# A change to a kernel

A Trainium2 kernel in Tile. Each change is traced through the code before it is run; then its result is given, and at the end why.

## The inputs

From the reference program:

~~~python
D_MODEL = 1024
BATCH = 1
SEQ = 512
DEPTH = 1
M_HEADS = 4
M_V_DIM = 128
M_QK_DIM = 64
M_CHUNK = 64
A_HEADS = 8
A_HEAD_DIM = 64
WINDOWS = (128, 512, 2048)
DILATIONS = (1, 4, 16)
ROT_DIM = A_HEAD_DIM // 4
ROPE_THETA = 500000.0
MIX_WIDTH = M_HEADS * M_V_DIM + A_HEADS * A_HEAD_DIM
IN_SPLITS = (M_HEADS * M_QK_DIM, M_HEADS * M_QK_DIM, M_HEADS * M_V_DIM, M_HEADS * M_V_DIM,
             4 * M_HEADS, A_HEADS * A_HEAD_DIM, A_HEADS * A_HEAD_DIM, A_HEADS * A_HEAD_DIM)
IN_COLS = sum(IN_SPLITS)
D_FF = 2816
N_MOD = 9
HALF_STEP = 0.5
EPS = 1e-6
NEG_INF = -1e30
DEPTH_2 = 2
RMS_EPS = 1e-6
LN_EPS = 1e-5
MIX_WIDTH_2 = D_MODEL
POOL_WIDTH = MIX_WIDTH_2 // 2
POOL_WINDOWS = (2, 4, 8, 16)
POOL_GROUPS = len(POOL_WINDOWS)
POOL_GROUP_DIM = POOL_WIDTH // POOL_GROUPS
SSM_WIDTH = MIX_WIDTH_2 - POOL_WIDTH
SSM_GROUP_DIM = 16
SSM_GROUPS = SSM_WIDTH // SSM_GROUP_DIM
SSM_STATE = 64
DT_MIN = 0.001
DT_MAX = 0.1
CONV_CHANNELS = D_MODEL
CONV_KERNEL = 31
def setup_inputs(seed=0):
    out = dict(first_inputs(seed))
    for name, value in second_inputs(seed + 1).items():
        if name != "x":
            out[name + "_2"] = value
    return out
def setup_inputs(seed=0):
    import zlib
    import numpy as np
    out = dict(_drawn_inputs(seed))
    spreads = {}
    factors = {'g_ffn1': 8.0,
     'g_mix': 7.428,
     'g_q': 8.0,
     'g_k': 8.0,
     'g_mh': 64.0,
     'g_ffn2': 8.0,
     'pool_scale_2': 3.244,
     'ssm_log_dt_2': 19.77,
     'ssm_a_re_2': 64.0,
     'ssm_a_im_2': 19.319,
     'ssm_b_re_2': 30.32,
     'ssm_b_im_2': 29.632,
     'ssm_c_re_2': 30.032,
     'ssm_c_im_2': 30.176,
     'conv_b_2': 4.371,
     'conv_ln_g_2': 2.742,
     'conv_ln_b_2': 8.0}
    for name, (base, spread) in spreads.items():
        noise = np.random.default_rng([zlib.crc32(name.encode()), seed]).standard_normal(out[name].shape)
        drawn = base * np.exp(spread * noise) if base else spread * noise
        out[name] = __import__('jax').numpy.asarray(drawn.astype(out[name].dtype))
    for name, factor in factors.items():
        out[name] = (out[name] * factor).astype(out[name].dtype)
    return out
~~~

## The kernel

This version passes the check below. Parts that the changes do not touch are left out, as marked.

~~~python
import math
from contextlib import ExitStack, contextmanager
import numpy as np
import concourse.bass as bass
import concourse.tile as tile
from concourse import mybir
F32 = mybir.dt.float32
F32R = mybir.dt.float32r
BF16 = mybir.dt.bfloat16
I32 = mybir.dt.int32
AF = mybir.ActivationFunctionType
ALU = mybir.AluOpType
AX = mybir.AxisListType
PSUM = bass.MemoryType.PSUM
P = 128
S = 512
D = 1024
NB = D // P
FF = 2816
NF = FF // P
EPS = 1e-6
NEG = -1e30
HALF = {None: slice(0, S), 0: slice(0, S // 2), 1: slice(S // 2, S)}
TB = {None: range(4), 0: range(2), 1: range(2, 4)}
BUFS = {"t": 10, "h": 16}
GF = 26
WR, WS = 4, 6
WA = 4
FIRST = 3
FIRST_PRIO = 300
H_LATER = 100
TAIL1, TAIL2, TAIL3 = 2, 3, 3
class Ctx:
    def __init__(self, tc, stack):
        self.tc = tc
        self.nc = tc.nc
        pool = lambda name, **kw: stack.enter_context(tc.tile_pool(name=name, **kw))
# ... lines 38 to 41 left out
        self.raws = pool("raws", bufs=4, side="right")
        self.blk = pool("blk", bufs=1, side="right")
        self.sm = pool("sm", bufs=16, side="right")
        self.acc = pool("acc", bufs=4, space=PSUM)
# ... lines 46 to 49 left out
    def name(self, s):
        self.n += 1
        return f"{s}{self.n}"
    def b(self, dt=F32, tag="t"):
        return (self.act if tag == "h" else self.blk).tile([P, S], dt, tag=tag, name=self.name(tag), bufs=BUFS[tag])
    @contextmanager
    def region(self, name, side="right", ring=False):
        with ExitStack() as st:
            open_ = lambda n, sd: st.enter_context(self.tc.tile_pool(name=n, bufs=1, side=sd))
            if ring:
                self.rings.append(open_(name + "g", "left"))
            p = open_(name, side)
            self.regions.append(p)
            yield p
            self.regions.pop()
            if ring:
                self.rings.pop()
    @property
    def X(self):
        return self.regions[-1]
    def xb(self, tag, bufs, dt=F32, pool=None):
        if tag == "g":
            pool = self.rings[-1]
        return (pool or self.X).tile([P, S], dt, tag=tag, name=self.name(tag), bufs=bufs)
    def xc(self, shape, name, dt=F32, pool=None):
        return (pool or self.X).tile(shape, dt, tag=name, name=name, bufs=1)
    def small(self, n, dt=F32):
        assert n <= 64
        t = self.sm.tile([P, 64], dt, tag="s", name=self.name("s"))
        return t[:, :n]
    def c(self, shape, name, dt=F32):
        return self.const.tile(shape, dt, tag=name, name=name)
    def pacc(self):
        return self.acc.tile([P, 512], F32, tag="acc", name=self.name("pa"))
    def paux(self):
        return self.aux.tile([P, 512], F32, tag="aux", name=self.name("px"))
    @contextmanager
    def later(self, n):
        with self.tc.high_priority(offset=-n):
            yield
def split(g, hi, lo, src, eng=None):
    g.nc.scalar.activation(hi, src, AF.Copy)
    (eng or g.nc.vector).tensor_tensor(lo, src, hi.bitcast(F32), ALU.subtract)
def load_w(g, src, kk, cols):
    nc = g.nc
    raw = g.raws.tile([P, S], F32, tag="wr", name=g.name("wr"), bufs=WR)
    hi = g.w.tile([P, S], F32R, tag="wh", name=g.name("wh"), bufs=WS)
    lo = g.w.tile([P, S], F32R, tag="wl", name=g.name("wl"), bufs=WS)
    n = kk * cols
    v = lambda t: t[:, :n].rearrange("p (k n) -> p k n", k=kk)
    nc.sync.dma_start(v(raw), src)
    split(g, hi[:, :n], lo[:, :n], raw[:, :n])
    return v(hi), v(lo)
def mm3(g, out, lh, ll, rh, rl, start, stop):
    nc = g.nc
    nc.tensor.matmul(out, lhsT=lh, rhs=rh, start=start, stop=False)
    nc.tensor.matmul(out, lhsT=lh, rhs=rl, start=False, stop=False)
    nc.tensor.matmul(out, lhsT=ll, rhs=rh, start=False, stop=stop)
def kview(w, r0, kk, c0, cols):
    return w[r0:r0 + kk * P, c0:c0 + cols].rearrange("(k p) n -> p k n", p=P)
def load_cols(g, w, kk, c0, cols, r0=0):
    out = []
    step = S // cols
    for k in range(0, kk, step):
        n = min(step, kk - k)
        hi, lo = load_w(g, kview(w, r0 + k * P, n, c0, cols), n, cols)
        out += [(hi[:, j, :], lo[:, j, :]) for j in range(n)]
    return out
def gemm(g, out, wk, act, m=None):
    n = len(wk)
    for k in range(n):
        wh, wl = wk[k]
        ah, al = act[k]
        mm3(g, out, wh, wl, ah, al, k == 0, k == n - 1)
def timed(ap):
    return ap.rearrange("p (c j) -> p j c", j=4)
def phased(ap):
    return ap.rearrange("p (j c) -> p j c", j=4)
def flip_blocks(g, src):
    p = g.paux()
    for i in range(4):
        s = slice(i * P, (i + 1) * P)
        g.nc.tensor.transpose(p[:, s], src[i], g.ident[:])
    return p
class Feed:
    def __init__(self, g, w, cols, act, ahead=2):
        self.g, self.w, self.cols, self.act = g, w, list(cols), act
        self.ready = []
        self.ahead = ahead
    def load(self):
        while self.cols and len(self.ready) < self.ahead:
            self.ready.append(load_cols(self.g, self.w, len(self.act), self.cols.pop(0), P))
    def next(self):
        self.load()
        wk = self.ready.pop(0)
        p = self.g.pacc()
        gemm(self.g, p[:], wk, self.act)
        self.load()
        return p
def fm_gemm(g, w, c0, act, bank=None):
    wk = load_cols(g, w, len(act), c0, P)
    p = bank() if bank else g.pacc()
    gemm(g, p[:], wk, act)
    return p
def fm_group(g, w, cols, act, n=NB):
    ps = [g.pacc() if i < 4 else g.paux() for i in range(len(cols))]
    for k0 in range(0, n, 4):
        wks = [load_cols(g, w, min(4, n - k0), c0, P, r0=k0 * P) for c0 in cols]
        steps = [(k, i) for k in range(k0, min(k0 + 4, n)) for i in range(len(cols))]
        for k, i in steps:
            mm3(g, ps[i][:], *wks[i][k - k0], *act[k], k == 0, k == n - 1)
    return ps
def halves_out(g, w, blocks, rows, r0, acts, evac):
    wks = [load_cols(g, w, rows, m * P, P, r0=r0) for m in blocks]
    ps = [g.pacc() for _ in blocks]
    for h in range(2):
        for m, p, wk in zip(blocks, ps, wks):
            s = HALF[h]
            gemm(g, p[:, s], wk, [(hi[:, s], lo[:, s]) for hi, lo in acts])
            evac(m, p, h)
def halves_in(g, wks, nrm, bank):
    ps = [bank() for _ in wks]
    for h in range(2):
        act = nrm.acts(h)
        steps = [(k, i) for k in range(NB) for i in range(len(wks))]
        if h:
            steps.sort(key=lambda s: s[1])
        for k, i in steps:
            mm3(g, ps[i][:, HALF[h]], *wks[i][k], *act[k], k == 0, k == NB - 1)
    return ps
def rsqrt_small(g, out, v, n, V=None):
    nc = g.nc
    V = V or nc.vector
    s = g.small(n)
    nc.scalar.activation(s, v, AF.Sqrt)
    r = g.small(n)
    nc.vector.reciprocal(r, s)
    q = g.small(n)
    nc.vector.scalar_tensor_tensor(q, r, -0.5, r, op0=ALU.mult, op1=ALU.mult)
    V.tensor_tensor(q, q, v, ALU.mult)
    nc.vector.scalar_tensor_tensor(out, q, 1.5, r, op0=ALU.add, op1=ALU.mult)
class SumSq:
    def __init__(self, g):
        self.g = g
        self.t = None
    def add(self, t, scale=1.0, h=None):
        g, nc = self.g, self.g.nc
        s = HALF[h]
        q = g.b()
        nc.scalar.activation(q[:, s], t[:, s], AF.Square, scale=scale)
        if self.t is None:
            self.t = q
        else:
            nc.vector.tensor_tensor(self.t[:, s], self.t[:, s], q[:, s], ALU.add)
    def phases(self):
        g = self.g
        p = g.paux()
        for j in range(4):
            g.nc.tensor.matmul(p[:, j:j + 1], lhsT=self.t[:, j::4], rhs=g.ones[:, :1], start=True, stop=True)
        return p[:, :4]
    def cols(self, h=None):
        g, nc = self.g, self.g.nc
        p = g.paux()
        blocks = TB[h]
        for j, i in enumerate(blocks):
            nc.tensor.matmul(p[:, j:j + 1], lhsT=self.t[:, i * P:(i + 1) * P], rhs=g.ones[:, :1], start=True, stop=True)
        return p[:, :len(blocks)]
def bcast_cols(g, r):
    p = g.paux()
    for i in range(r.shape[1]):
        g.nc.tensor.matmul(p[:, i * P:(i + 1) * P], lhsT=r[:, i:i + 1].to_broadcast([P, P]), rhs=g.ident[:], start=True, stop=True)
    return p
def rstd_cols(g, ss, eps=EPS, V=None):
    nc = g.nc
    n = ss.shape[1]
    v = g.small(n)
    (V or nc.vector).tensor_scalar(v, ss, 1.0 / D, eps, op0=ALU.mult, op1=ALU.add)
    r = g.small(n)
    rsqrt_small(g, r, v, n, V)
    return r
def sqrt_table(g):
    w = g.small(1)
    g.nc.scalar.activation(w, g.ones[:, :1], AF.Sqrt)
class ModNorm:
    def __init__(self, g, a, sh):
        self.g = g
        self.s = SumSq(g)
        self.a, self.sh = a, sh
        self.h = []
    def add(self, b, h=None):
        if b == 0:
            sqrt_table(self.g)
        self.s.add(self.g.x[b], h=h)
        if b == NB - 1:
            self.finish(h)
    def finish(self, h):
# ... lines 246 to 249 left out
        R = bcast_cols(g, rstd_cols(g, self.s.cols(h)))
# ... lines 251 to 258 left out
    def acts(self, h=None):
        s = HALF[h]
        return [(hi[:, s], lo[:, s]) for hi, lo in self.h]
# ... lines 262 to 264 left out
def flat(ap):
    return ap if len(ap.shape) == 1 else ap.rearrange("a b -> (a b)")
def row_load(g, ins, rows, eng=None):
    st = g.b()
    r = 0
    out = {}
    for nm, k in rows:
        (eng or g.nc.sync).dma_start(st[r:r + k, :P], flat(ins[nm]).rearrange("(r p) -> r p", p=P))
        out[nm] = (r, k)
        r += k
    return st, out
def row_cols(g, loaded, name):
    nc = g.nc
    st, out = loaded
    n = sum(k for _, k in out.values())
    p = g.paux()
    nc.tensor.transpose(p[:, :n], st[:n, :P], g.ident[:n, :n])
    t = g.c([P, n], name)
    nc.vector.tensor_copy(t[:], p[:, :n])
    return {nm: t[:, a:a + k] for nm, (a, k) in out.items()}
def setup(g, ins):
# ... lines 286 to 290 left out
    g.ident = g.c([P, P], "ident")
# ... lines 292 to 295 left out
    for i in range(4):
        t = g.X.tile([P, D], F32, tag="wa", name=g.name("xt"), bufs=WA)
# ... lines 298 to 315 left out
def after(g, t, dep):
    g.nc.vector.tensor_copy(t, dep)
def load_x(g, xt):
    nc = g.nc
    ss = g.small(4)
    for i in range(4):
        q = g.X.tile([P, D], F32, tag="ada", name=g.name("q"), bufs=2)
        nc.scalar.activation(q[:], xt[i][:], AF.Square, accum_out=ss[:, i:i + 1])
    r = rstd_cols(g, ss, V=nc.gpsimd)
    g.x = [g.res.tile([P, S], F32, tag=f"x{b}", name=f"x{b}") for b in range(NB)]
# ... lines 326 to 334 left out
    R = g.b()
    nc.scalar.activation(R[:], p[:], AF.Copy)
    return R
def pair_load(g, w, c0, k0):
    t = g.xb("g", GF)
    v = t[:].rearrange("p (k n) -> p k n", k=2)
    g.nc.sync.dma_start(v, kview(w, k0 * P, 2, c0, 256))
    return v
def ada_loads(g, ins, part):
    w = ins["w_ada"].rearrange("o d n -> (o d) n")
    sh, sc = [], []
    for k in range(0, NB, 2):
        for chunk, out in ((0, sh), (1, sc)):
            v = pair_load(g, w, chunk * D + part * 256, k)
            out += [v[:, 0, :], v[:, 1, :]]
    return sh, sc
def ada_part(g, tiles, part):
    nc = g.nc
    sh, sc = tiles
    acc = g.xb("adah", 2)[:, :256]
# ... lines 355 to 369 left out
def first_weights(g, w, k0):
    out = [[None] * 6 for _ in range(2)]
    for cols in ((0, P), (FF, FF + P), (2 * P, FF + 2 * P)):
# ... lines 373 to 379 left out
        hi = g.w.tile([P, S], F32R, tag="wh", name=g.name("wh"), bufs=WS)
        lo = g.w.tile([P, S], F32R, tag="wl", name=g.name("wl"), bufs=WS)
        split(g, hi[:], lo[:], raw[:])
        for i, c0 in enumerate(cols):
# ... lines 384 to 388 left out
def ada_steps(g, ins, chunk):
# ... lines 390 to 392 left out
    def step(k):
        if k == 0:
            st["acc"] = g.X.tile([P, D], F32, tag="ada", name=g.name("ada"), bufs=2)
        acc = st["acc"]
        t = g.X.tile([P, D], F32, tag="wa", name=g.name("wa"), bufs=WA)
# ... lines 398 to 419 left out
def modvec(g, i):
    return g.mod[:, 8 * i:8 * i + 8]
def scale_cols(g, name, gname, i):
    a = g.c([P, 8], name)
    g.nc.vector.scalar_tensor_tensor(a[:], modvec(g, i), 1.0, g.cols[gname], op0=ALU.add, op1=ALU.mult)
    return a
def half_gate(g, name, i):
    a = g.c([P, 8], name)
    g.nc.vector.tensor_scalar(a[:], modvec(g, i), 0.5, None, op0=ALU.mult)
    return a
def ffn(g, h, wgu, wdown, gate, side, after, cuts, rate=1, first=None, ring=0, side_later=0, nrm=None, tail=0):
# ... lines 431 to 436 left out
    def do_side(n):
        for _ in range(n):
            with g.later(side_later):
                next(side, None)
    def evac(m, p, h=None):
        s = HALF[h]
        nc.vector.scalar_tensor_tensor(g.x[m][:, s], p[:, s], gt[:, m:m + 1], g.x[m][:, s], op0=ALU.mult, op1=ALU.add)
        if f1 == NF:
            after(m, h)
    for f0, f1 in zip(cuts, cuts[1:]):
        gs = []
# ... lines 448 to 466 left out
        for m in range(n):
            wk = load_cols(g, wd, f1 - f0, m * P, P, r0=f0 * P)
            p = g.pacc()
            gemm(g, p[:], wk, gs)
            evac(m, p)
            do_side(1)
        if n < NB:
            halves_out(g, wd, range(n, NB), f1 - f0, f0 * P, gs, evac)
    do_side(1000)
def consts():
    return {"k_ident": np.eye(P, dtype=np.float32)}
def part1(g, ins, extra):
# ... lines 479 to 483 left out
    tiles = ada_loads(g, ins, 0)
    R = load_x(g, xt)
    def blocks(part):
        ada_part(g, tiles, part)
        for b in range(2 * part, 2 * part + 2):
            t = g.b()
            hi, lo = g.b(F32R, "h"), g.b(F32R, "h")
            sh = modvec(g, 0)[:, b:b + 1]
            nc.vector.scalar_tensor_tensor(t[:], g.x[b][:], g.a1[:, b:b + 1], R[:], op0=ALU.mult, op1=ALU.mult)
            nc.scalar.activation(hi[:], t[:], AF.Identity, bias=sh)
            nc.vector.scalar_tensor_tensor(lo[:], t[:], sh, hi[:].bitcast(F32), op0=ALU.add, op1=ALU.subtract)
            h.append((hi[:], lo[:]))
    ps = [g.pacc() if i < 4 else g.paux() for i in range(6)]
    for part in range(4):
        with g.later(-FIRST_PRIO if part else 0):
            blocks(part)
        if len(wk) <= part:
            wk.append(first_weights(g, wg, 2 * part))
        if part < 3:
# ... lines 503 to 505 left out
        if part == 3:
            steps.sort(key=lambda s: s[1])
        for k, i in steps:
            mm3(g, ps[i][:], *wk[part][k][i], *h[2 * part + k], part + k == 0, 2 * part + k == NB - 1)
    rows = []
    side = [lambda: rows.append(row_load(g, ins, ROWS1))]
    for ch in (2, 4, 3, 5, 7, 6, 8):
        side += ada_steps(g, ins, ch)
        if ch in extra:
            side.append(extra[ch])
        if ch == 2:
            side.append(lambda: g.cols.update(row_cols(g, rows[0], "cols1")))
    gates = []
    def gate():
        if not gates:
            gates.append(half_gate(g, "gt1", 2))
        return gates[0]
    nrm = ModNorm(g, lambda: g.a2, modvec(g, 3))
    def add(m, h):
        if m == 0:
            g.a2 = scale_cols(g, "a2", "g_mix", 4)
        nrm.add(m, h)
    ffn(g, h, ins["w_gu1"], ins["w_down1"], gate, (f() for f in side), add, (0, 11, 22), rate=2, first=ps, ring=GF, tail=TAIL1)
    return nrm
NP = 8
GM = 24
GATES_LATER = 200
GATE_K = 3
MH = 4
AH = 8
def rope_consts():
    inv = (np.float32(500000.0) ** (-2.0 * np.arange(8, dtype=np.float32) / 16)).astype(np.float32)
    ang = np.arange(S, dtype=np.float32)[:, None] * inv[None, :]
    a = ang.astype(np.float64)
    c, s = np.cos(a), np.sin(a)
    kc = np.concatenate([c, c], 1).reshape(4, P, 16).transpose(1, 0, 2)
    ks = np.concatenate([-s, s], 1).reshape(4, P, 16).transpose(1, 0, 2)
    return np.ascontiguousarray(kc, np.float32), np.ascontiguousarray(ks, np.float32)
MW = 896
def attn_mask():
    d = np.abs(np.arange(P)[:, None] + 384 - np.arange(MW)[None, :])
    n = (d <= 64).astype(np.int64) + ((d % 4 == 0) & (d <= 256)) + ((d % 16 == 0) & (d <= 1024))
    return np.where(n > 0, np.log(np.maximum(n, 1)), NEG).astype(np.float32)
def mix_consts():
    kc, ks = rope_consts()
    i = np.arange(P)
    tri = np.zeros((P, 2, P), np.float32)
    tri[:, 0, :] = np.where(i[:, None] > i[None, :], -NEG, 0.0)
    tri[:, 1, :] = np.where(i[:, None] < i[None, :], -NEG, 0.0)
    reset = np.ones((36, S), np.float32)
    reset[0:32, 0::P] = 0.0
    reset[32:36, P - 1::P] = 0.0
    return {"k_rc": kc, "k_rs": ks, "k_amask": attn_mask(), "k_tri": tri, "k_reset": reset}
def mix_loads(g, ins, pool):
    nc = g.nc
    xc = lambda shape, name, dt=F32: g.xc(shape, name, dt, pool)
    dep = modvec(g, 2)[:, 7:8]
    dma = nc.gpsimd.dma_start
# ... lines 564 to 566 left out
    g.rcs = [xc([P, 4, 16], "rc"), xc([P, 4, 16], "rs")]
    g.qkrow = {nm: xc([P, 32], nm + "row") for nm in ("g_q", "g_k")}
    g.qkcol = {nm: xc([P, 1], nm + "col") for nm in ("g_q", "g_k")}
    g.gbias = xc([P, 1], "gbias")
    after(g, g.amask[:, :1], dep)
# ... lines 572 to 587 left out
    for t, nm in zip(g.rcs, ("k_rc", "k_rs")):
        dma(t[:], ins[nm])
    for nm in ("g_q", "g_k"):
        v = flat(ins[nm])
        row = g.qkrow[nm]
# ... lines 593 to 598 left out
def mix_tables(g, pool):
# ... lines 600 to 610 left out
    for nm, f in (("g_q", 0.125), ("g_k", 1.0)):
        row, col = g.qkrow[nm], g.qkcol[nm]
# ... lines 613 to 615 left out
        tb = lambda c: row[:, None, c:c + 16].to_broadcast([P, 4, 16])
        nc.vector.scalar_tensor_tensor(tabc[:], rc[:], f, tb(0), op0=ALU.mult, op1=ALU.mult)
        nc.vector.scalar_tensor_tensor(tabs[:], rs[:], f, tb(16), op0=ALU.mult, op1=ALU.mult)
        if f != 1.0:
            c2 = xc([P, 1], nm + "col2")
            after(g, c2[:], dep)
            nc.vector.tensor_scalar(c2[:], col[:], f, None, op0=ALU.mult)
            for o in (0, 64):
                nc.vector.memset(c2[o:o + 16, :], 1.0)
            col = c2
        g.rope[nm] = (tabc, tabs, col)
    g.gmh = g.cols["g_mh"]
def load_pair(g, w, k, cols):
    raw = g.raws.tile([P, S], F32, tag="wr", name=g.name("wr"), bufs=WR)
    hi = g.w.tile([P, S], F32R, tag="wh", name=g.name("wh"), bufs=WS)
    lo = g.w.tile([P, S], F32R, tag="wl", name=g.name("wl"), bufs=WS)
    n = S // len(cols)
    for i, c0 in enumerate(cols):
        g.nc.sync.dma_start(raw[:, i * n:(i + 1) * n], w[k * P:(k + 1) * P, c0:c0 + n])
    split(g, hi[:], lo[:], raw[:])
    v = lambda t: t[:].rearrange("p (k n) -> p k n", k=1)
    return v(hi), v(lo)
def token_major(g, w, c0, h, evac, step=None):
    nc = g.nc
    ps = [g.pacc() for _ in range(4)]
    for k in range(NB):
        hi, lo = load_w(g, kview(w, k * P, 1, c0, 512), 1, 512) if isinstance(c0, int) else load_pair(g, w, k, c0)
        hh, hl = h[k]
        if k == GATE_K:
            g.mark = lo[:36, 0, :1].bitcast(F32)
        for tb in range(4):
            ts = slice(tb * P, (tb + 1) * P)
            mm3(g, ps[tb][:], hh[:, ts], hl[:, ts], hi[:, 0, :], lo[:, 0, :], k == 0, k == NB - 1)
        if step:
            step(k)
    for tb in range(4):
        evac(tb, ps[tb])
def qk_prep(g, w, c0, h, nm, stacked):
    nc = g.nc
    tabc, tabs, col = g.rope[nm]
    q4 = [g.xb("g", GM) for _ in range(4)]
    ss = g.small(32)
    def evac(tb, p):
        sq = g.b()
        nc.scalar.activation(sq[:], p[:], AF.Square)
        nc.vector.tensor_reduce(ss[:, tb * 8:tb * 8 + 8], sq[:].rearrange("p (h e) -> p h e", e=64), AX.X, ALU.add)
        nc.scalar.activation(q4[tb][:], p[:], AF.Copy)
    token_major(g, w, c0, h, evac)
    v = g.small(32)
    nc.vector.tensor_scalar(v, ss, 1.0 / 64, EPS, op0=ALU.mult, op1=ALU.add)
    r = g.small(32)
    rsqrt_small(g, r, v, 32)
    for tb in range(4):
        a = q4[tb][:].rearrange("p (h e) -> p h e", e=64)
        nc.vector.tensor_tensor(a, a, r[:, tb * 8:tb * 8 + 8, None].to_broadcast([P, 8, 64]), ALU.mult)
        m = g.b()
        v1 = m[:, 0:128].rearrange("p (h e) -> p h e", h=8)
        v2 = m[:, 128:256].rearrange("p (h e) -> p h e", h=8)
        nc.vector.tensor_tensor(v1, a[:, :, 0:16], tabc[:, tb, None, :].to_broadcast([P, 8, 16]), ALU.mult)
        nc.vector.tensor_tensor(v2[:, :, 0:8], a[:, :, 8:16], tabs[:, tb, None, 0:8].to_broadcast([P, 8, 8]), ALU.mult)
        nc.vector.tensor_tensor(v2[:, :, 8:16], a[:, :, 0:8], tabs[:, tb, None, 8:16].to_broadcast([P, 8, 8]), ALU.mult)
        nc.vector.tensor_tensor(a[:, :, 0:16], v1, v2, ALU.add)
    out = []
    yield out
    for b in range(4):
        p = g.paux()
        for tb in range(4):
            nc.tensor.transpose(p[:, tb * P:(tb + 1) * P], q4[tb][:, b * P:(b + 1) * P], g.ident[:])
        out += stacked_block(g, p, col) if stacked else crossed_block(g, p, col)
def wide(g, dt):
    return g.X.tile([P, 2 * S], dt, tag="v", name=g.name("v"), bufs=4)
def v_prep(g, w, c0, h):
    nc = g.nc
    out = []
    def evac(tb, p):
        t = wide(g, F32R)[:].rearrange("p (h a e) -> p h a e", h=AH, a=2)
        split(g, t[:, :, 0, :], t[:, :, 1, :], p[:].rearrange("p (h e) -> p h e", e=64))
        out.append(t)
    token_major(g, w, c0, h, evac)
    return out
def attn_scores(g, hd, q, k, den):
    nc = g.nc
    kh, kl = k[hd]
    sc = []
    mn = g.small(4)
    for tb in range(4):
        p = g.pacc()
        ts = slice(tb * P, (tb + 1) * P)
        one = slice(tb, tb + 1)
        nc.tensor.matmul(p[:], lhsT=q[hd][:, ts], rhs=kh[:], start=True, stop=False)
        nc.tensor.matmul(p[:], lhsT=q[hd][:, ts], rhs=kl[:], start=False, stop=True)
        t = g.b()
        d = 2 * tb + hd % 2
        nc.vector.tensor_tensor_reduce(t[:], p[:], g.amask[:, 384 - tb * P:384 - tb * P + S], -1.0, 3e38, op0=ALU.add, op1=ALU.min, accum_out=mn[:, one])
        nc.scalar.activation(t[:], t[:], AF.Exp, scale=-1.0, bias=mn[:, one], accum_out=den[:, d:d + 1])
        sc.append(t)
    return sc
def attn_values(g, hd, sc, v, dst):
    nc = g.nc
    po = (hd % 2) * 64
    ps = slice(po, po + 64)
    pts = []
    for sb in range(4):
        p = g.paux()
        for tb in range(4):
            nc.tensor.transpose(p[:, tb * P:(tb + 1) * P], sc[tb][:, sb * P:(sb + 1) * P], g.ident[:])
        hi, lo = g.xb("p", NP, F32R), g.xb("p", NP, F32R)
        split(g, hi[:], lo[:], p[:])
        pts.append((hi, lo))
    o = g.paux()
    for sb in range(4):
        vv = v[sb][:, hd, :, :].rearrange("p a e -> p (a e)")
        for i, pt in enumerate(pts[sb]):
            nc.tensor.matmul(o[:], lhsT=vv, rhs=pt[:], start=(sb == 0 and i == 0), stop=(sb == 3 and i == 1))
    nc.scalar.activation(dst[ps, :], o[64:, :], AF.Copy)
    nc.vector.tensor_tensor(dst[ps, :], dst[ps, :], o[:64, :], ALU.add)
def attn_pair(g, den, t):
    nc = g.nc
    rd = g.small(8)
    nc.vector.reciprocal(rd, den)
    rx = g.b()
    nc.gpsimd.tensor_copy(rx[:].rearrange("p (a e) -> p a e", e=64), rd[:, :, None].to_broadcast([P, 8, 64]))
    p = g.paux()
    for tb in range(4):
        ts = slice(tb * P, (tb + 1) * P)
        nc.tensor.matmul(p[:, ts], lhsT=rx[:, ts], rhs=g.ident[:], start=True, stop=True)
    nc.vector.tensor_tensor(t[:], t[:], p[:], ALU.mult)
    hi, lo = g.b(F32R, "h"), g.b(F32R, "h")
    split(g, hi[:], lo[:], t[:])
    return hi[:], lo[:]
def attention(g, q, k, v):
    out = []
    den = [g.small(8) for _ in range(AH // 2)]
    sc = attn_scores(g, 0, q, k, den[0])
    for hd in range(AH):
        nxt = attn_scores(g, hd + 1, q, k, den[(hd + 1) // 2]) if hd + 1 < AH else None
        if hd % 2 == 0:
            o = g.xb("g", GM)
        attn_values(g, hd, sc, v, o)
        if hd % 2:
            out.append(attn_pair(g, den[hd // 2], o))
        sc = nxt
    return out
def stacked_block(g, p, scale):
    nc = g.nc
    out = []
    for r in (slice(0, 64), slice(64, P)):
        t = g.xb("g", GM, F32R)
        f = scale if isinstance(scale, float) else scale[r, :]
        nc.scalar.activation(t[:64, :], p[r, :], AF.Copy, scale=f)
        nc.vector.scalar_tensor_tensor(t[64:, :], p[r, :], f, t[:64, :].bitcast(F32), op0=ALU.mult, op1=ALU.subtract)
        out.append(t)
    return out
def crossed_block(g, p, scale, tag="h"):
    nc = g.nc
    out = []
    for r in (slice(0, 64), slice(64, P)):
        hi, x = g.xb("g", GM, F32R), (g.b(F32R, "h") if tag == "h" else g.xb("g", GM, F32R))
        f = scale if isinstance(scale, float) else scale[r, :]
        nc.gpsimd.memset(hi[64:, :].bitcast(F32), 0.0)
        nc.scalar.activation(hi[:64, :], p[r, :], AF.Copy, scale=f)
        nc.scalar.activation(x[64:, :], p[r, :], AF.Copy, scale=f)
        nc.vector.scalar_tensor_tensor(x[:64, :], p[r, :], f, hi[:64, :].bitcast(F32), op0=ALU.mult, op1=ALU.subtract)
        out.append((hi, x))
    return out
class Gates:
    pass
def gate_weights(g, w, c0):
    nc = g.nc
    raw = g.w.tile([P, NB, 16], F32, tag="wg", name="wgr", bufs=1)
    nc.sync.dma_start(raw[:], kview(w, 0, NB, c0, 16))
    gw = []
    for half in range(2):
        t = [g.w.tile([P, S], F32R, tag=tg, name=g.name("g" + tg), bufs=WS) for tg in ("wh", "wl")]
# ... lines 790 to 797 left out
def mlstm_gates(g, p):
    nc = g.nc
    R = 36
    def t(nm):
        return (g.b() if nm in ("li", "lfx", "lfa", "e1", "e2", "e3", "en", "u") else g.xb("g", GM))[:R]
    li, x, a = t("li"), t("lfx"), t("lfa")
    nc.scalar.activation(li[:], p[0:R, :], AF.Identity, bias=g.gbias[0:R, :])
    nc.scalar.activation(x[:], p[64:64 + R, :], AF.Identity, bias=g.gbias[64:64 + R, :])
    nc.scalar.activation(a[:], x[:], AF.Abs)
    nc.scalar.activation(a[:], a[:], AF.Exp, scale=-1.0)
    nc.scalar.activation(a[:], a[:], AF.Ln, bias=1.0)
    nc.vector.scalar_tensor_tensor(x[:], x[:], 0.0, a[:], op0=ALU.min, op1=ALU.subtract)
    bc, u, M = t("bc"), t("u"), t("M")
    F_, B_ = slice(0, 4), slice(32, 36)
# ... lines 812 to 814 left out
    nc.vector.tensor_tensor_scan(bc[B_, ::-1], g.reset[B_, ::-1], x[B_, ::-1], 0.0, op0=ALU.mult, op1=ALU.add)
    nc.vector.tensor_tensor(u[:], li[:], bc[:], ALU.subtract)
    bt = g.small(4)
    nc.vector.memset(bt, 0.0)
# ... lines 819 to 848 left out
    G = Gates()
# ... lines 850 to 852 left out
    ident = g.xc([R, R], "identg")
    nc.gpsimd.tensor_copy(ident[:, :1], G.gate)
    nc.gpsimd.tensor_copy(ident[:], g.ident[:R, :R])
    for half, rows in ((0, (u, e1)), (1, (e2, e3, en))):
# ... lines 857 to 872 left out
        for kk in [kk for kk, vv in G.c.items() if isinstance(vv, tuple) and vv[0] == half]:
            i = G.c[kk][1]
            G.c[kk] = t2[:, i * R:(i + 1) * R]
def mlstm_head(g, hd, G, q, k, v1, hm, ss):
    nc = g.nc
    ex = []
    for d in range(2):
        row = d * 32 + hd
        pb, pd = g.paux(), g.paux()
        for pp, last in ((pb, True), (pd, False)):
            nc.tensor.matmul(pp[:], lhsT=g.sel[:, row:row + 1].to_broadcast([P, P]), rhs=G.m[:], start=True, stop=last)
        nc.tensor.matmul(pd[:], lhsT=g.identb[:], rhs=g.tri[:, d, None, :].to_broadcast([P, 4, P]), start=False, stop=True)
        es = []
        for j in range(4):
            e = g.xb("p", NP)
            js = slice(j * P, (j + 1) * P)
            nc.scalar.activation(e[:, js], pd[:, js], AF.Exp, scale=-1.0, bias=G.c["u", j][:, row:row + 1])
            for i in (range(j + 1, 4) if d == 0 else range(j)):
                iss = slice(i * P, (i + 1) * P)
                nc.scalar.activation(e[:, iss], pb[:, iss], AF.Exp, scale=-1.0, bias=G.c[f"e{abs(i - j)}", j][:, row:row + 1])
            es.append(e)
        ex.append(es)
    yield
    qh, ql = q[hd]
    for j in range(4):
        p = g.pacc()
        js = slice(j * P, (j + 1) * P)
        nc.tensor.matmul(p[:], lhsT=k[hd][:, js], rhs=qh[:], start=True, stop=False)
        nc.tensor.matmul(p[:], lhsT=k[hd][:, js], rhs=ql[:], start=False, stop=True)
        for d, r in ((0, slice(j * P, S)), (1, slice(0, (j + 1) * P))):
            nc.vector.tensor_tensor(ex[d][j][:, r], ex[d][j][:, r], p[:, r], ALU.mult)
    for tb in range(4):
        ts = slice(tb * P, (tb + 1) * P)
        po_ = g.paux()
        o = po_[:, :258].rearrange("p (d n) -> p d n", d=2)
        for d in range(2):
            js = range(tb + 1) if d == 0 else range(tb, 4)
            for j in js:
                nc.tensor.matmul(o[:, d, :], lhsT=ex[d][j][:, ts], rhs=v1[j][:, hd, :], start=(j == js[0]), stop=(j == js[-1]))
        rd = g.small(2)
        en = G.c["en", tb][:, hd:hd + 33:32]
        nc.vector.scalar_tensor_tensor(rd, o[:, :, 128], -1.0, en, op0=ALU.mult, op1=ALU.max)
        nc.vector.tensor_tensor(rd, rd, o[:, :, 128], ALU.max)
        nc.vector.reciprocal(rd, rd)
        dst = hm[tb][:, hd * P:(hd + 1) * P]
        nc.vector.tensor_scalar(dst, o[:, 0, 0:128], rd[:, 0:1], None, op0=ALU.mult)
        nc.vector.scalar_tensor_tensor(dst, o[:, 1, 0:128], rd[:, 1:2], dst, op0=ALU.mult, op1=ALU.add)
        sq = g.b()
        nc.scalar.activation(sq[:, :P], dst, AF.Square, accum_out=ss[:, tb * 4 + hd:tb * 4 + hd + 1])
def mixer1(g, ins, nrm, gate, after):
    nc = g.nc
    w = ins["w_in"].rearrange("o d n -> (o d) n")
    pg, *pk = halves_in(g, [gate_weights(g, w, 1536)] + [load_cols(g, w, NB, 256 + i * P, P) for i in range(2)], nrm, g.pacc)
    h = nrm.acts()
    gates = mlstm_gates(g, pg)
    mk = [t for p in pk for t in stacked_block(g, p, 0.125)]
    mq = [t for i in range(2) for t in crossed_block(g, fm_gemm(g, w, i * P, h, g.paux), 1.0, "g")]
    with g.later(GATES_LATER):
        G = next(gates)
    v1 = [wide(g, F32)[:, :4 * 129].rearrange("p (h e) -> p h e", h=4) for _ in range(4)]
    for t in v1:
        nc.vector.memset(t[:, :, 128:129], 1.0)
    def evac_v(tb, p):
        nc.scalar.activation(v1[tb][:, :, 0:128], p[:].rearrange("p (h e) -> p h e", h=4), AF.Copy)
    token_major(g, w, 512, h, evac_v)
    G.gate = g.mark
    next(gates, None)
    hm = [g.xb("g", GM) for _ in range(4)]
    ss = g.small(16)
    heads = [mlstm_head(g, i, G, mq, mk, v1, hm, ss) for i in range(4)]
    def advance(i):
        next(heads[i], None)
        if i < 3:
            next(heads[i + 1], None)
    next(heads[0])
    advance(0)
    qp = qk_prep(g, w, 1552, h, "g_q", True)
    q = next(qp)
    advance(1)
    gs = []
    def evac_o(tb, p):
        s = g.xb("g", GM)
        nc.scalar.activation(s[:], p[:], AF.Sigmoid)
        gs.append(s)
    token_major(g, w, 1024, h, evac_o)
    next(qp, None)
    advance(2)
    kp = qk_prep(g, w, 2064, h, "g_k", False)
    k = next(kp)
    advance(3)
    vv, r = g.small(16), g.small(16)
    nc.vector.tensor_scalar(vv, ss, 1.0 / P, EPS, op0=ALU.mult, op1=ALU.add)
    rsqrt_small(g, r, vv, 16)
    for tb in range(4):
        for hd in range(4):
            c = slice(hd * P, (hd + 1) * P)
            nc.vector.scalar_tensor_tensor(hm[tb][:, c], hm[tb][:, c], r[:, tb * 4 + hd:tb * 4 + hd + 1], gs[tb][:, c], op0=ALU.mult, op1=ALU.mult)
    v = v_prep(g, w, 2576, h)
    next(kp, None)
    act = []
    for b in range(4):
        p = g.paux()
        for tb in range(4):
            nc.tensor.transpose(p[:, tb * P:(tb + 1) * P], hm[tb][:, b * P:(b + 1) * P], g.ident[:])
        hi, lo = g.b(F32R, "h"), g.b(F32R, "h")
        nc.scalar.activation(hi[:], p[:], AF.Copy, scale=g.gmh[:, b:b + 1])
        nc.vector.scalar_tensor_tensor(lo[:], p[:], g.gmh[:, b:b + 1], hi[:].bitcast(F32), op0=ALU.mult, op1=ALU.subtract)
        act.append((hi[:], lo[:]))
    act += attention(g, q, k, v)
    wo = ins["w_out"].rearrange("o d n -> (o d) n")
    def evac(m, p, h=None):
        s = HALF[h]
        nc.vector.scalar_tensor_tensor(g.x[m][:, s], p[:, s], gate[:, m:m + 1], g.x[m][:, s], op0=ALU.mult, op1=ALU.add)
        after(m, h)
    for m, p in enumerate(fm_group(g, wo, [i * P for i in range(4)], act)):
        evac(m, p)
    for m in range(4, NB - TAIL2):
        evac(m, fm_gemm(g, wo, m * P, act))
    halves_out(g, wo, range(NB - TAIL2, NB), NB, 0, act, evac)
MAGIC = 12582912.0
LOG2E = 1.4426950408889634
LN2H = 0.693145751953125
LN2L = 1.428606765330187e-06
TPI = (6.28125, 0.0019350051879882812, 3.01991598196e-07)
S5_BETWEEN = ((2, 1), (5, 3, 4), (8, 6, 7), (11, 9, 10))
S5P = ''
NQ = 16
CT = 4
NCH = S // CT
def expf(g, out, z, n):
    nc = g.nc
    c, k, f, q = g.small(n), g.small(n), g.small(n), g.small(n)
    V = nc.vector
    V.tensor_scalar(c, z, -87.3, 88.3, op0=ALU.max, op1=ALU.min)
    V.tensor_scalar(k, c, LOG2E, MAGIC, op0=ALU.mult, op1=ALU.add)
    V.tensor_scalar(k, k, -MAGIC, None, op0=ALU.add)
# ... lines 1009 to 1021 left out
def cmul(g, outr, outi, a, b, n):
    nc = g.nc
    (ar, ai), (br, bi) = a, b
    t1, t2 = g.small(n), g.small(n)
    V = nc.vector
    V.tensor_tensor(t1, ar, br, ALU.mult)
    V.tensor_tensor(t2, ai, bi, ALU.mult)
    t3, t4 = g.small(n), g.small(n)
    V.tensor_tensor(t3, ar, bi, ALU.mult)
    V.tensor_tensor(t4, ai, br, ALU.mult)
    V.tensor_tensor(outr, t1, t2, ALU.subtract)
    V.tensor_tensor(outi, t3, t4, ALU.add)
class Ssm:
    def __init__(self, pool):
        self.pool = pool
        self.blocks = []
def ssm_consts():
    t = np.ones((P, 4, 16), np.float32)
    for i, w in enumerate((2, 4, 8, 16)):
        t[:, i, :w] = w / np.arange(1, w + 1, dtype=np.float32)
    return {"k_pos": t}
def ssm_cols(g, ins, m):
    nc = g.nc
    V = nc.vector
# ... lines 1046 to 1082 left out
    nc.scalar.activation(sh, r, AF.Sin, scale=0.5)
# ... lines 1084 to 1096 left out
    den, kr, ki, t = g.small(16), g.xc([P, 16], "kr", pool=m.pool), g.xc([P, 16], "ki", pool=m.pool), g.small(16)
# ... lines 1098 to 1114 left out
    for _ in range(2):
# ... lines 1116 to 1128 left out
    V = nc.vector
# ... lines 1130 to 1170 left out
def ssm_bc(g, ins, m):
    nc = g.nc
    V = nc.vector
# ... lines 1174 to 1202 left out
def blockdiag(g, dst, j, src, pw, b, conj_neg):
    nc = g.nc
    V = nc.vector
    q = slice(4 * b, 4 * b + 4)
    xr, xi = src[:, 0, q, :], src[:, 1, q, :]
    H = (slice(0, 64), slice(64, 128))
# ... lines 1209 to 1226 left out
def ssm_block(g, b, m):
    nc = g.nc
    V = nc.vector
    v5 = lambda t: t[:].rearrange("p (q j g h) -> p q j g h", q=4, j=4, g=2)
    pw = lambda j: (m.pr[:, j - 1, :], m.pi[:, j - 1, :])
    Q = [g.b(), g.b()]
# ... lines 1233 to 1256 left out
    T = g.xb("T", 4, pool=m.pool)
# ... lines 1258 to 1270 left out
    O = [g.xb("O", 8, pool=m.pool), g.xb("O", 8, pool=m.pool)]
# ... lines 1272 to 1277 left out
def ssm_prep(g, ins, m):
    yield from ssm_cols(g, ins, m)
    yield from ssm_bc(g, ins, m)
    for b in range(4):
        yield from ssm_block(g, b, m)
def s5_flip(g, b, Z):
    U = g.xb("U", 2)
    g.nc.scalar.activation(U[:], flip_blocks(g, [Z[:, b, q, :] for q in range(4)])[:], AF.Copy)
    return U
def s5_in(g, b, U, m):
    nc = g.nc
    V = nc.vector
# ... lines 1290 to 1323 left out
        c0 = slice(q * P, (q + 1) * P - 1)
# ... lines 1325 to 1332 left out
    hi, lo = g.xb("O", 8, F32R, pool=m.pool), g.xb("O", 8, F32R, pool=m.pool)
    split(g, hi[:], lo[:], p[:])
    return hi[:], lo[:]
def pool_block(g, i, u, pw, pos):
    nc = g.nc
    V = nc.vector
    w = 2 << i
    a = u
    for k in range(i + 1):
        sft = 1 << k
        o = g.b()
        E = nc.gpsimd if "p" in S5P else V
# ... lines 1345 to 1355 left out
def evac_scaled(g, R, p, t=None):
    t = t or g.b()
    g.nc.vector.tensor_tensor(t[:], p[:], R, ALU.mult)
    return t
def scaled_input(g, cols, b, by_time=False):
    nc = g.nc
    hi, lo = g.b(F32R, "h"), g.b(F32R, "h")
    c = cols[:, b:b + 1]
    x = timed(g.x[b][:]) if by_time else phased(g.x[b][:])
    nc.scalar.activation(phased(hi[:]), x, AF.Copy, scale=c)
    nc.vector.scalar_tensor_tensor(phased(lo[:]), x, c, phased(hi[:].bitcast(F32)), op0=ALU.mult, op1=ALU.subtract)
    return hi[:], lo[:]
class EvenNorm:
    def __init__(self, g):
        self.g = g
        self.s1, self.s2 = SumSq(g), SumSq(g)
        self.u = []
        self.ge = g.c([P, 8], "gfen")
        g.nc.vector.tensor_tensor(self.ge[:], g.cols["g_final"], g.cols["even_norm_2"], ALU.mult)
    def add(self, b, h=None):
        g = self.g
        self.u.append(scaled_input(g, self.ge, b, True))
        self.s1.add(g.x[b])
        self.s2.add(g.x[b], scale=g.cols["g_final"][:, b:b + 1])
# ... lines 1380 to 1393 left out
def out_blocks(g, w, act, after, tail=0):
    def evac(m, p, h=None):
        s = HALF[h]
        g.nc.vector.tensor_tensor(g.x[m][:, s], g.x[m][:, s], p[:, s], ALU.add)
        after(m, h)
    for m, p in enumerate(fm_group(g, w, [i * P for i in range(4)], act)):
        evac(m, p)
    for m in range(4, NB - tail):
        evac(m, fm_gemm(g, w, m * P, act))
    if tail:
        halves_out(g, w, range(NB - tail, NB), NB, 0, act, evac)
def even(g, ins, nrm, m, after):
    nc = g.nc
    V = nc.vector
# ... lines 1408 to 1414 left out
    Z = g.X.tile([P, 4, 4, P], F32, tag="Z", name="Z", bufs=1)
    zv = Z[:].rearrange("p b q (j h) -> p (b q) j h", j=4)
    feed = Feed(g, w, [i * P for i in range(4)] + [1024 + j * P for j in range(8)], u5)
    def evac_u(j, p):
        nc.scalar.activation(zv[:, :, j, :], p[:].rearrange("p (a h) -> p a h", h=32), AF.Copy, scale=rc[:, j:j + 1])
# ... lines 1420 to 1424 left out
    def u_block(i):
        u = g.b()
        p = feed.next()
        V.tensor_tensor(timed(u[:]), phased(p[:]), phased(R5[:]), ALU.mult)
        pools.append(pool_block(g, i, u, pw, pos))
        next(pools[i])
    def z_block(j):
        t = evac_scaled(g, R5[:], feed.next(), g.xb("sz", 4) if j >= 4 else None)
        nc.scalar.activation(t[:], t[:], AF.Silu)
        if j < 4:
            yp.append(next(pools[j]))
            V.tensor_tensor(yp[j][:], yp[j][:], t[:], ALU.mult)
        else:
            sz.append(t)
    def block(f):
        (u_block if f < 4 else z_block)(f if f < 4 else f - 4)
    U = s5_flip(g, 0, Z)
    block(0)
    st = s5_in(g, 0, U, m)
    for b in range(1, 5):
# ... lines 1445 to 1447 left out
        if b < 4:
            U = s5_flip(g, b, Z)
        block(first)
        nxt = s5_in(g, b, U, m) if b < 4 else None
# ... lines 1452 to 1459 left out
        hi, lo = (g.xb("win", 8, F32R, pool=m.pool) for _ in range(2))
# ... lines 1461 to 1469 left out
        hi, lo = g.xb("T", 4, F32R, pool=m.pool), g.xb("yp", 4, F32R)
# ... lines 1471 to 1474 left out
TAPS = 31
ODD_PLAN = "f0 f1 P6 f2 G6 f3 C6 G7 P4 O6 C7 G4 z0 O7 C4 G5 z1 z2 O4 C5 z3 O5 z4".split()
GP = 4
DV = 2
DP = 8
DT = 2
LB = 4
NI = 36
PE_BLOCKS = (4, 5, 6, 7)
TAP_LATER = 200
MU_SUM = (6,0,7,1,4)
Z1, MUP = 5, 6
ZR = 6
LN_EPS = 1e-5
class PlainNorm:
    def __init__(self, g, cols):
        self.g = g
        self.s = SumSq(g)
        self.u = []
        self.c = cols
    def add(self, b, h=None):
        self.u.append(scaled_input(self.g, self.c, b))
        self.s.add(self.g.x[b])
    def finish(self):
        g, nc = self.g, self.g.nc
        r = rstd_cols(g, self.s.cols())
        R = g.xc([P, S], "R6")
        nc.scalar.activation(R[:], bcast_cols(g, r)[:], AF.Copy)
        return R, r
def odd_consts():
    m = (np.arange(P)[:, None] % 32 == np.arange(32)[None, :]).astype(np.float32)
    return {"k_i32": m}
# ... lines 1507 to 1537 left out
def conv_dve(g, b, gp, cs):
    nc = g.nc
    c = g.xb("cn", 2)
    nc.vector.tensor_scalar(c[:], gp[:, 0:S], g.cw[:, 0, b:b + 1], g.cols["conv_b_2"][:, b:b + 1], op0=ALU.mult, op1=ALU.add)
    for k in range(1, TAPS):
        yield
        nc.vector.scalar_tensor_tensor(c[:], gp[:, k:k + S], g.cw[:, k, b:b + 1], c[:], op0=ALU.mult, op1=ALU.add)
    o = cs[b] = g.xb("c", 8)
    nc.scalar.activation(phased(o[:]), timed(c[:]), AF.Copy)
def conv_flip(g, b, Z):
    nc = g.nc
    G = g.X.tile([P, 4, 8 + P], F32, tag="G", name=g.name("G"), bufs=2)
    nc.gpsimd.memset(G[:, :, :8], 0.0)
    p = flip_blocks(g, [Z[:, b % 2, q, :] for q in range(4)])
    nc.scalar.activation(G[:, :, 8:], p[:].rearrange("p (q c) -> p q c", q=4), AF.Copy)
    return G
def conv_pe(g, b, G):
    nc = g.nc
    p = g.pacc()
    for q in range(4):
        L = g.X.tile([P, NI, 32], F32, tag="L", name=g.name("L"), bufs=LB)
# ... lines 1559 to 1566 left out
def conv_out(g, b, t):
    p = flip_blocks(g, [t[:, (3 - j) * P:(4 - j) * P] for j in range(4)])
    c = g.xb("c", 8)
    g.nc.scalar.activation(c[:], p[:], AF.Identity, bias=g.cols["conv_b_2"][:, b:b + 1])
    return c
def odd(g, ins, nrm, after):
    nc = g.nc
    V = nc.vector
# ... lines 1575 to 1579 left out
    def drip(n):
        with g.later(TAP_LATER):
            while n and taps:
                if next(taps[0], 0) == 0:
                    taps.pop(0)
                n -= 1
    def fm_block(b):
        pg = feed.next()
        s = evac_scaled(g, R6[:], pg)
        nc.scalar.activation(s[:], s[:], AF.Sigmoid)
        V.tensor_tensor(s[:], s[:], R6[:], ALU.mult)
        pv = feed.next()
        gp = g.X.tile([P, 30 + S], F32, tag="gp", name=g.name("gp"), bufs=GP)
        V.memset(gp[:, :30], 0.0)
        V.tensor_tensor(timed(gp[:, 30:]), phased(s[:]), phased(pv[:]), ALU.mult)
        taps.append(conv_dve(g, b, gp, cs))
    def pair(b):
        Z = g.X.tile([P, 2, 4, P], F32, tag="Z", name=g.name("Z"), bufs=2)
        zv = Z[:].rearrange("p b q (j h) -> p (b q) j h", j=4)
        def evac(j, p):
            s = g.b()
            nc.scalar.activation(s[:, :256], p[:, :256], AF.Sigmoid, scale=rc[:, j:j + 1])
            v = lambda t: t.rearrange("p (a h) -> p a h", h=32)
            V.scalar_tensor_tensor(zv[:, :, j, :], v(p[:, 256:]), rc[:, j:j + 1], v(s[:, :256]), op0=ALU.mult, op1=ALU.mult)
        token_major(g, w, (D + b * P, b * P), u6, evac, lambda k: drip(DT))
        return Z
# ... lines 1606 to 1608 left out
    def z_block(b):
        t = evac_scaled(g, R6[:], feed.next(), g.xb("sz", 8))
        nc.scalar.activation(t[:], t[:], AF.Silu)
        sz.append(t)
        drip(DV)
    Gs = {}
    def step(op, b):
        if op == "f":
            fm_block(b)
# ... lines 1618 to 1647 left out
    R = bcast_cols(g, rstd_cols(g, ss.cols(), LN_EPS))
# ... lines 1649 to 1656 left out
        hi, lo = g.b(F32R, "h"), g.b(F32R, "h")
# ... lines 1658 to 1662 left out
    def __init__(self, g, out):
        self.g = g
        self.s = SumSq(g)
        self.o = [[g.xb("o", 8) for _ in range(2)] for _ in range(4)]
        self.pending = None
        self.out = out.rearrange("o (t i) d -> (o i) t d", t=P)
# ... lines 1669 to 1697 left out
    def finish(self, h):
        g, nc = self.g, self.g.nc
        r = rstd_cols(g, self.s.cols(h))
        for n, i in enumerate(TB[h]):
            for j in range(2):
                o = self.o[i][j]
                if j:
                    nc.vector.tensor_scalar(o[:], o[:], r[:, n:n + 1], None, op0=ALU.mult)
                else:
                    nc.scalar.activation(o[:], o[:], AF.Copy, scale=r[:, n:n + 1])
                nc.sync.dma_start(self.out[i, :, j * S:(j + 1) * S], o[:])
def all_consts():
    d = {"k_ident": np.eye(P, dtype=np.float32)}
    for f in (mix_consts, ssm_consts, odd_consts):
        d.update(f())
    return d
PREP_LATER = 100
# ... lines 1715 to 1727 left out
            def side():
                yield from odd_setup(g, ins)
                yield from ssm_prep(g, ins, m)
# ... lines 1731 to 1738 left out
def kernel(**inputs):
# ... lines 1740 to 1745 left out
    for name, a in data.items():
        arrays["in_" + name] = a
        aps[name] = nc.dram_tensor("in_" + name, a.shape, mybir.dt.from_np(a.dtype), kind="ExternalInput").ap()
    out = nc.dram_tensor("out_0", (1, S, D), F32, kind="ExternalOutput").ap()
# ... lines 1750 to 1754 left out
~~~

## The check

Each version is built for the chip and then run in the instruction-level simulator with its race detector on. The run must end, and the outputs must be finite and agree with the reference within bounds. A version can fail by a data race, a semaphore race, a deadlock, NaN or inf, wrong values, a read of memory that it has not written, or a refusal by the build. The simulator fills memory that was never written with NaN and refuses most reads of bytes that still belong to an earlier tile. Tile gives a tile its slot at its first write; tiles of one tag take their slots in the order in which the code first writes them, while other ready work may be reordered; a deadlock over slots is found when the kernel is built. The race detector takes semaphore waits and drains, with what follows from them, as order. Queue order serves between TensorE's matmuls and transposes, except in the row-tile case below; on another engine it does not order a compute instruction's write after an earlier compute instruction's read, whatever the distance. It also counts as data races, when nothing orders them, two engines on one PSUM bank and 32-partition quadrant, reads included; two matmuls from different row tiles of one tiling mode into one bank and quadrant; and two Pool instructions in which different Q7 cores both read or both write the same 16 partitions, the cores being counted from each operand's start partition. A wait on an engine's compute instruction covers its earlier compute instructions. Most reads of SBUF or PSUM bytes last written under another tensor's name are refused, padding included.

## Change 1, to the kernel above

~~~diff
--- before.py
+++ after.py
@@ -533,6 +533,8 @@
 GATE_K = 3
 MH = 4
 AH = 8
+V_STEP = 1
+EARLY = 1
 def rope_consts():
     inv = (np.float32(500000.0) ** (-2.0 * np.arange(8, dtype=np.float32) / 16)).astype(np.float32)
     ang = np.arange(S, dtype=np.float32)[:, None] * inv[None, :]
@@ -681,25 +683,27 @@
         p = g.paux()
         for tb in range(4):
             nc.tensor.transpose(p[:, tb * P:(tb + 1) * P], q4[tb][:, b * P:(b + 1) * P], g.ident[:])
-        out += stacked_block(g, p, col) if stacked else crossed_block(g, p, col)
+        out += stacked_block(g, p, col) if stacked else crossed_block(g, p, col, "g")
+        if not stacked:
+            yield
 def wide(g, dt):
     return g.X.tile([P, 2 * S], dt, tag="v", name=g.name("v"), bufs=4)
-def v_prep(g, w, c0, h):
+def v_prep(g, w, c0, h, step):
     nc = g.nc
     out = []
     def evac(tb, p):
         t = wide(g, F32R)[:].rearrange("p (h a e) -> p h a e", h=AH, a=2)
         split(g, t[:, :, 0, :], t[:, :, 1, :], p[:].rearrange("p (h e) -> p h e", e=64))
         out.append(t)
-    token_major(g, w, c0, h, evac)
+    token_major(g, w, c0, h, evac, step)
     return out
-def attn_scores(g, hd, q, k, den):
+def attn_scores(g, hd, q, k, den, bank):
     nc = g.nc
     kh, kl = k[hd]
     sc = []
     mn = g.small(4)
     for tb in range(4):
-        p = g.pacc()
+        p = bank()
         ts = slice(tb * P, (tb + 1) * P)
         one = slice(tb, tb + 1)
         nc.tensor.matmul(p[:], lhsT=q[hd][:, ts], rhs=kh[:], start=True, stop=False)
@@ -743,18 +747,19 @@
     hi, lo = g.b(F32R, "h"), g.b(F32R, "h")
     split(g, hi[:], lo[:], t[:])
     return hi[:], lo[:]
-def attention(g, q, k, v):
+def attention(g, q, k, v, den, early, between):
     out = []
-    den = [g.small(8) for _ in range(AH // 2)]
-    sc = attn_scores(g, 0, q, k, den[0])
+    ready = list(early)
     for hd in range(AH):
-        nxt = attn_scores(g, hd + 1, q, k, den[(hd + 1) // 2]) if hd + 1 < AH else None
+        while len(ready) <= min(hd + 1, AH - 1):
+            n = len(ready)
+            ready.append(attn_scores(g, n, q, k, den[n // 2], g.pacc))
         if hd % 2 == 0:
             o = g.xb("g", GM)
-        attn_values(g, hd, sc, v, o)
+        attn_values(g, hd, ready[hd], v, o)
         if hd % 2:
             out.append(attn_pair(g, den[hd // 2], o))
-        sc = nxt
+        between(hd)
     return out
 def stacked_block(g, p, scale):
     nc = g.nc
@@ -937,7 +942,7 @@
     token_major(g, w, 512, h, evac_v)
     G.gate = g.mark
     next(gates, None)
-    hm = [g.xb("g", GM) for _ in range(4)]
+    hm = [g.xb("hm", 4) for _ in range(4)]
     ss = g.small(16)
     heads = [mlstm_head(g, i, G, mq, mk, v1, hm, ss) for i in range(4)]
     def advance(i):
@@ -949,36 +954,42 @@
     qp = qk_prep(g, w, 1552, h, "g_q", True)
     q = next(qp)
     advance(1)
-    gs = []
-    def evac_o(tb, p):
-        s = g.xb("g", GM)
-        nc.scalar.activation(s[:], p[:], AF.Sigmoid)
-        gs.append(s)
-    token_major(g, w, 1024, h, evac_o)
+    kp = qk_prep(g, w, 2064, h, "g_k", False)
+    k = next(kp)
     next(qp, None)
     advance(2)
-    kp = qk_prep(g, w, 2064, h, "g_k", False)
-    k = next(kp)
-    advance(3)
+    v = v_prep(g, w, 2576, h, lambda i: advance(3) if i == V_STEP else None)
     vv, r = g.small(16), g.small(16)
     nc.vector.tensor_scalar(vv, ss, 1.0 / P, EPS, op0=ALU.mult, op1=ALU.add)
     rsqrt_small(g, r, vv, 16)
-    for tb in range(4):
+    def evac_o(tb, p):
+        s = g.b()
+        nc.scalar.activation(s[:], p[:], AF.Sigmoid)
         for hd in range(4):
             c = slice(hd * P, (hd + 1) * P)
-            nc.vector.scalar_tensor_tensor(hm[tb][:, c], hm[tb][:, c], r[:, tb * 4 + hd:tb * 4 + hd + 1], gs[tb][:, c], op0=ALU.mult, op1=ALU.mult)
-    v = v_prep(g, w, 2576, h)
-    next(kp, None)
-    act = []
-    for b in range(4):
-        p = g.paux()
-        for tb in range(4):
-            nc.tensor.transpose(p[:, tb * P:(tb + 1) * P], hm[tb][:, b * P:(b + 1) * P], g.ident[:])
-        hi, lo = g.b(F32R, "h"), g.b(F32R, "h")
-        nc.scalar.activation(hi[:], p[:], AF.Copy, scale=g.gmh[:, b:b + 1])
-        nc.vector.scalar_tensor_tensor(lo[:], p[:], g.gmh[:, b:b + 1], hi[:].bitcast(F32), op0=ALU.mult, op1=ALU.subtract)
-        act.append((hi[:], lo[:]))
-    act += attention(g, q, k, v)
+            nc.vector.scalar_tensor_tensor(hm[tb][:, c], hm[tb][:, c], r[:, tb * 4 + hd:tb * 4 + hd + 1], s[:, c], op0=ALU.mult, op1=ALU.mult)
+    den = [g.small(8) for _ in range(AH // 2)]
+    early = []
+    def during_o(i):
+        next(kp, None)
+        if i >= 4 and len(early) < EARLY:
+            early.append(attn_scores(g, len(early), q, k, den[0], g.paux))
+    token_major(g, w, 1024, h, evac_o, during_o)
+    def memory():
+        act = []
+        for b in range(4):
+            p = g.paux()
+            for tb in range(4):
+                nc.tensor.transpose(p[:, tb * P:(tb + 1) * P], hm[tb][:, b * P:(b + 1) * P], g.ident[:])
+            hi, lo = g.b(F32R, "h"), g.b(F32R, "h")
+            nc.scalar.activation(hi[:], p[:], AF.Copy, scale=g.gmh[:, b:b + 1])
+            nc.vector.scalar_tensor_tensor(lo[:], p[:], g.gmh[:, b:b + 1], hi[:].bitcast(F32), op0=ALU.mult, op1=ALU.subtract)
+            act.append((hi[:], lo[:]))
+            yield act
+    mem = memory()
+    act = [None]
+    rest = attention(g, q, k, v, den, early, lambda hd: act.__setitem__(0, next(mem)) if hd >= AH - 4 else None)
+    act = act[0] + rest
     wo = ins["w_out"].rearrange("o d n -> (o d) n")
     def evac(m, p, h=None):
         s = HALF[h]
~~~

### Trace

1. The hunks in order.
- Constants: `V_STEP = 1` and `EARLY = 1` are added.
- `qk_prep`: k blocks take `crossed_block(..., "g")`, so their second tile moves from tag "h" (16) to tag "g" (GM = 24). There is a `yield` after each k block.
- `v_prep`: takes a `step` and hands it to `token_major`.
- `attn_scores`: takes its PSUM bank function as an argument.
- `attention`: takes `den`, early scores and a `between` callback.
- `mixer1`, `hm`: the four tiles move from tag "g" to a new tag "hm" (4).
- `mixer1`, order: k projection, q transposes, head 2, v projection with `advance(3)` at step 1, then the o projection with k transposes and head 0's scores inside it. Sigmoid outputs go to tag "t" (10). The memory-side `act` blocks are made during heads 4 to 7.

2. `qk_prep` and tag "g". After `advance(1)`, heads 0 and 1 have released their `mk` and `mq` tiles, which leaves 2 + 4 = 6. The q part of `q4` holds 4 and the k part holds 4. The q stack writes 6 tiles before the b = 3 transposes free its `q4`: 6 + 4 + 4 + 6 = 20 without gate tiles. The old order had 6 + hm 4 + q4 4 + gs 4 + 6 = 24 without gate tiles, which equals GM; that no gate tile is likely to be still held in this ring there is a guess. The new count fits.

3. Do the k blocks fit in tag "g"? Once head 3 has ended, q holds 8 and k's `q4` holds 4. Blocks 0 to 2 write 12, giving 24. Block 3's transposes come before its writes and free the four `q4` tiles: 8 + 16 = 24. The first `o` tile of `attention` needs one slot, and head 0's scores free `q[0]` and both tiles of `k[0]` before it. The count is exact and it closes, provided head 3 completes.

4. Operands of the moved x tile: ScalarE and VectorE write its two halves from PSUM, and GpSimd only clears `hi[64:]` in SBUF. Every row of both tiles is written before the scores read it, and all engines are legal for their memories.

5. `next(kp, None)` in `during_o` runs for i = 0..7. Trips 0 to 3 produce blocks 0 to 3, and trip 4 ends the generator. At i = 4 `k` has 8 pairs, so `attn_scores` for head 0 finds `k[0]`. It uses `g.paux`, so it takes no "acc" bank while the o projection holds four. The choice is sound.

6. Tag "t": head 0's four score tiles, one sigmoid tile at a time, then head 1's four give 8 or 9 out of 10. Tag "h": the 16 `h` tiles die with the o projection. Then 8 memory tiles and 8 pair tiles make 16, and k no longer takes any. Both close.

7. `memory` is advanced at hd = 4, 5, 6 and 7. `act` is one shared list and holds four pairs at the last trip, followed by `rest` with four. The order of the 8 blocks matches `w_out` as before.

8. Now `v_prep` with `advance(3)`. `token_major` runs `ps = [g.pacc() for _ in range(4)]`, and `self.acc = pool("acc", bufs=4, space=PSUM)`. At k = 0 the loop over tb starts all four groups, so all four "acc" slots are taken. They remain needed through k = 7 and are read last in `evac(tb, ps[tb])`.

9. At k = 1 `step(1)` calls `advance(3)`, that is `next(heads[3], None)`. Head 3's first stage (its exponentials) was traced by `advance(2)`, so this call is the second stage. It begins with `p = g.pacc()` for j = 0, then `nc.tensor.matmul(p[:], lhsT=k[hd][:, js], rhs=qh[:], ...)`. This is a fifth "acc" tile while four are live, and the diff does not alter `mlstm_head`.

10. Is that enough to stop the build? Not by itself. The v projection's matmuls for k = 2..7 do not depend on head 3, and ready work may be placed before head 3's stalled matmul. The groups could finish, `evac` could read a bank, and head 3 could then take it. The question becomes whether `evac` can run without head 3.

11. `evac` in `v_prep` writes `wide(g, F32R)`, which is `g.X.tile([P, 2 * S], dt, tag="v", ..., bufs=4)`. The four slots of tag "v" in the same region were first written by `v1 = [wide(g, F32)... for _ in range(4)]`, through the memset of column 128 and `evac_v`. The readers of `v1[j]` are the value matmuls of every head: `rhs=v1[j][:, hd, :]`. For head 3 these run over all j = 0..3, since d = 0 at tb = 3 reads all four and d = 1 at tb = 0 reads all four. No `v1` tile is released before head 3's second stage.

12. The chain: `split` for tb = 0 needs a "v" slot, hence head 3's value matmuls. Those read `ex[d][j]`, which `nc.vector.tensor_tensor(ex[d][j][:, r], ex[d][j][:, r], p[:, r], ALU.mult)` produces from head 3's "acc" tile `p`. That tile needs an "acc" slot, all four of which are held by the v projection until `split` has read them. `split` waits on head 3 and head 3 waits on `split`.

13. Can reordering break it? Head 3's `p` could escape only by being first written before `ps[3]`. But one tag's tiles are first written in code order, and k = 0 and k = 1 of `token_major` come before `step(1)`. Head 3 needs at least one "acc" slot, and none is free after `ps[3]` starts. In the old order `advance(3)` ended before `v_prep` began, so no "acc" bank of the v projection was held.

14. Do hidden lines matter? The bank count, the "v" count, `token_major`, `v_prep` and `mlstm_head` are all printed in full. The size of the aux pool is not printed, and it plays no part in this cycle.

15. Remaining places. In `evac_o` the scale `r` is one small tile kept through the o projection. `den[0]` has columns 2·tb + hd % 2, all eight written by heads 0 and 1 before `attn_pair` reads them. The "p" ring holds head 3's eight exponentials until its second stage, and the attention tiles come later.

16. Weighing: the numerics, dtypes and the other tags hold. The one fault is a closed wait over two pools, "acc" (4) and "v" (4), and it is independent of timing. Slot deadlocks are found while the kernel is built, so the forecast is a deadlock at build time before any value is computed.

Verdict before the run: it deadlocks (chance of passing: 4 in 100).

### Result

The version deadlocked.

~~~text
DeadlockException: Deadlock detected!
Tile pa1099_5141 (needed by I-5142, InstMatmult from kernel.py::905) is waiting for a slot of tag 'acc' of pool 'acc' (bufs=4); all of that tag's slots are held by pa1089_5101, pa1090_5102, pa1091_5103, pa1092_5104.
Tile v1133_5325 (needed by I-5326, InstActivation from kernel.py::91) is waiting for a slot of tag 'v' of pool 'mix' (bufs=4); all of that tag's slots are held by v848_4076, v849_4077, v850_4078, v851_4079.
Tile wh1198_5558 (needed by I-5561, InstActivation from kernel.py::91) is waiting for a slot of tag 'wh' of pool 'w' (bufs=6); all of that tag's slots are held by wh1151_5357, wh1159_5392, wh1167_5427, wh1175_5462, wh1183_5497, wh1195_5540.
Tile wr1420_6280 (needed by I-6283, InstDMACopy from kernel.py::100) is waiting for a slot of tag 'wr' of pool 'raws' (bufs=4); all of that tag's slots are held by wr1197_5557, wr1200_5575, wr1414_6268, wr1417_6274.
If the tiles on a line above must be live at the same time, raise bufs= for their tag or give some of them another tag.
  line 1761, in kernel: with tile.TileContext(nc) as tc, ExitStack() as stack:
~~~

## Trying a fix

Steps 9 to 12 found it: pa1099_5141, head 3's score bank, waits on pa1089_5101 to pa1092_5104 of the v projection; v1133_5325 waits on v848_4076 to v851_4079, the `v1` tiles. Head 3 needs a bank outside "acc"; keeping `V_STEP` preserves the overlap.

~~~diff
--- before.py
+++ after.py
@@ -901,5 +901,5 @@
     qh, ql = q[hd]
     for j in range(4):
-        p = g.pacc()
+        p = g.paux() if hd == 3 else g.pacc()
         js = slice(j * P, (j + 1) * P)
         nc.tensor.matmul(p[:], lhsT=k[hd][:, js], rhs=qh[:], start=True, stop=False)
~~~

Head 3's four score banks now come from "aux", and each is free once its products are made. Its value matmuls can then end and release the `v1` tiles, so the v splits run and return the "acc" banks. The aux count and the total SBUF space with the new "hm" tag rest on left-out lines; the "g" ring fills exactly to 24. These are the remaining risks, and likely small. Chance of passing: 84 in 100.

The patched version passed the check.

The run confirms that head 3's second stage can stay inside the v projection once its scores leave "acc"; it was not run on a chip. The patch cures the fault and gives up no part of the change, though head 3 now shares "aux" with its value sums. "Head 3 needs a bank outside "acc"" holds while its second stage is traced inside the v projection, at any `V_STEP` from 0 to 7, while the projection's four tiles hold every "acc" slot, and while the v tiles share the four "v" slots with `v1`. Ahead of `v_prep`, as before the change, "acc" served. The aux count was a guess at left-out lines.

## Why change 1 failed

The check's text gives the deciding rule: tiles of one tag are first written in the order in which the code writes them. Reordering therefore cannot put head 3's score bank ahead of the four that `token_major` opens at k = 0. Before the change, `advance(3)` came ahead of `v_prep`, so head 3's "acc" tiles and its `v1` reads preceded the projection.

On a chip. The build stops while the instructions are being ordered, so no program exists and nothing reaches a chip.

The trace in hindsight. Steps 8 to 13 decided it, and the message names both halves of their cycle. Step 10 rightly did not stop at the fifth bank but asked whether `evac` could free one.

The recounts of tag "g" (20 without gate tiles, 24, then 24), of tag "h" (16) and of tag "t" (8 or 9 of 10) hold. Step 2's "no gate tile is likely to be still held" was a wrong guess at the left-out lines of `mlstm_gates`: `G.m` is a tag "g" tile, and head 3's first stage, traced by `advance(2)`, still reads it; the patched version keeps `GM` at 24 and builds, which settles that the ring suffices. Step 14 rightly kept the aux pool out of the cycle, and the patch relies on that. The runs showed no second fault.

To carry over. When a callback is run inside a loop that already holds every slot of a PSUM tag, check whether its work needs that same tag. If it does, check whether the loop's evacuation needs anything that only the callback's work can supply, be it data or, as here, slots of another tag.
